# A change to a kernel

A Trainium2 kernel in Tile. Each change is traced through the code before it is run; then its result is given, and at the end why.

## The inputs

From the reference program:

~~~python
D_MODEL = 1024
BATCH = 1
SEQ = 128
DEPTH = 2
DEC_BATCH = 1
DEC_SEQ = 256
PAST_LEN = 128
GRID_W = 64
DN_HEADS = D_MODEL // 128
DN_DK = 128
DN_DV = 128
DN_CHUNK = 64
CONV_K = 3
SC_WIDTH = D_MODEL
ATT_HEADS = D_MODEL // 128
ATT_KV_HEADS = ATT_HEADS // 4
HEAD_DIM = 128
Q_BLOCK = 128
ROPE_THETA = 10000.0
MLP_HIDDEN = 4 * D_MODEL
N_BRANCH = 3
RMS_EPS = 1e-6
IN_SIZES = (DN_HEADS * DN_DK, DN_HEADS * DN_DK, DN_HEADS * DN_DV, DN_HEADS * DN_DV, 2 * DN_HEADS, 2 * DN_HEADS, SC_WIDTH, SC_WIDTH, SC_WIDTH, ATT_HEADS * HEAD_DIM, ATT_KV_HEADS * HEAD_DIM, ATT_KV_HEADS * HEAD_DIM, N_BRANCH * D_MODEL)
IN_TOTAL = sum(IN_SIZES)
kernel_name = "hybrid_flow_prefix_trunk_step"
~~~

The reference program's inputs, by name, type and shape:

~~~text
x_prompt: float32 [1, 128, 1024]
x_sample: float32 [1, 256, 1024]
cache_k: float32 [1, 2, 128, 2, 128]
cache_v: float32 [1, 2, 128, 2, 128]
state_dn: float32 [1, 2, 2, 8, 128, 128]
c: float32 [1, 1024]
c_ctx: float32 [1024]
w_mod: float32 [2, 1024, 6144]
b_mod: float32 [2, 6144]
g_pre_mix: float32 [2, 1024]
g_post_mix: float32 [2, 1024]
g_pre_mlp: float32 [2, 1024]
g_post_mlp: float32 [2, 1024]
w_in: float32 [2, 1024, 11808]
w_conv_dn: float32 [2, 3, 3072]
a_log: float32 [2, 2, 8]
dt_bias: float32 [2, 2, 8]
g_dn_out: float32 [2, 128]
w_conv_sc: float32 [2, 3, 1024]
g_q: float32 [2, 128]
g_k: float32 [2, 128]
w_br_dn: float32 [2, 1024, 1024]
w_br_sc: float32 [2, 1024, 1024]
w_br_att: float32 [2, 1024, 1024]
w_out: float32 [2, 1024, 1024]
w_mlp_up: float32 [2, 1024, 4096]
w_mlp_down: float32 [2, 4096, 1024]
~~~

## The kernel

This version passes the check below. Parts that the changes do not touch are left out, as marked.

~~~python
from contextlib import ExitStack
import numpy as np
import concourse.bass as bass
import concourse.tile as tile
from concourse import mybir
F32 = mybir.dt.float32
F32R = mybir.dt.float32r
AF = mybir.ActivationFunctionType
ALU = mybir.AluOpType
AX = mybir.AxisListType
ADD, SUB, MUL = ALU.add, ALU.subtract, ALU.mult
P = 128
L = 2
H = 8
T = 384
EPS = 1e-6
STREAMS = ((0, 128), (128, 384))
CW = 1088
W_DK, W_DQ, W_DV, W_SB, W_SCG, W_SX, W_MG = 0, 8, 16, 24, 32, 40, 48
W_BRDN, W_BRSC, W_BRATT, W_OUT, W_UP, W_DOWN = 72, 80, 88, 96, 104, 136
NW = 168
SHARE = 4
def build(tc, aps):
    nc = tc.nc
    PE, ACT, DVE, POOL, SP = nc.tensor, nc.scalar, nc.vector, nc.gpsimd, nc.sync
    top = ExitStack()
    const = top.enter_context(tc.tile_pool(name="const", bufs=1))
    wp = top.enter_context(tc.tile_pool(name="wp", bufs=3))
    hp = top.enter_context(tc.tile_pool(name="hp", bufs=1))
    tr = top.enter_context(tc.tile_pool(name="tr", bufs=8))
    sm = top.enter_context(tc.tile_pool(name="sm", bufs=1))
# ... lines 32 to 34 left out
    def trt(name="tr"):
        return tr.tile([P, T], F32, tag="tr", name=name)
    def mmtile():
        return pmm.tile([P, 512], F32, tag="mm", name="mm")
    def axtile():
        return pax.tile([P, 512], F32, tag="ax", name="ax")
    ident = const.tile([P, P], F32, name="ident")
    ones = const.tile([P, P], F32, name="ones")
    utri = const.tile([P, P], F32, name="utri")
    ltri = const.tile([P, P], F32, name="ltri")
    sel = const.tile([P, 3, 3], F32, name="sel")
# ... lines 46 to 52 stand in the diff
    gn = const.tile([P, L, 4, 8], F32, name="gn")
    mod = const.tile([P, L, 6, 2, 8], F32, name="mod")
    gpre = const.tile([P, L, 2, 2, 8], F32, name="gpre")
    gpost = const.tile([P, L, 2, 2, 8], F32, name="gpost")
    cdn = const.tile([P, L, 24, 3], F32, name="cdn")
    csc = const.tile([P, L, 8, 3], F32, name="csc")
    gdn = const.tile([P, L], F32, name="gdn")
    gqc = const.tile([P, L], F32, name="gqc")
    alog = const.tile([P, L, 16], F32, name="alog")
# ... lines 62 to 64 left out
    xt = [hp.tile([P, T], F32, tag=f"xt{k}", name=f"xt{k}") for k in range(8)]
    ot = [hp.tile([P, T], F32, tag=f"ot{k}", name=f"ot{k}") for k in range(8)]
    a_hi = [hp.tile([P, T], F32R, tag=f"ah{k}", name=f"ah{k}") for k in range(8)]
# ... lines 68 to 117 stand in the diff
            DVE.tensor_scalar(out=dg[:, t * P:(t + 1) * P], in0=ident, scalar1=y[:, t:t + 1], scalar2=None, op0=MUL)
        rb = axtile()
        for t in range(3):
            PE.matmul(rb[:, t * P:(t + 1) * P], lhsT=ones, rhs=dg[:, t * P:(t + 1) * P], start=True, stop=True)
# ... lines 122 to 128 stand in the diff
            wh, wl = hi[:, k * P:(k + 1) * P], lo[:, k * P:(k + 1) * P]
            PE.matmul(ps[:, :T], lhsT=wh, rhs=ah, start=first and k == 0, stop=False)
            PE.matmul(ps[:, :T], lhsT=wh, rhs=al, start=False, stop=False)
            PE.matmul(ps[:, :T], lhsT=wl, rhs=ah, start=False, stop=last and k == 7)
            if k in (2, 5):
                slot()
    hacts = list(zip(h_hi, h_lo))
    items = []
    threads = []
    done = set()
# ... lines 139 to 152 stand in the diff
        def run(_):
            while any(n not in done for n in names):
                slot()
        items.append(((), run))
    def DRAIN():
# ... lines 158 to 172 stand in the diff
        def half(kh):
# ... lines 174 to 181 stand in the diff
                        ah = h_hi[kk][:, t * P:(t + 1) * P]
                        al = h_lo[kk][:, t * P:(t + 1) * P]
                        wh, wl = hi[:, k * n:(k + 1) * n], lo[:, k * n:(k + 1) * n]
# ... lines 185 to 193 stand in the diff
    def setup():
        SP.dma_start(csil[:, :, 0:2], aps["cond"])
        for t_, n_ in ((sel, "sel"), (ident, "ident"), (bmod, "bmod"), (gn, "gn")):
            SP.dma_start(t_, aps[n_])
        POOL.memset(csil[:, :, 2:32], 0.0)
# ... lines 199 to 206 stand in the diff
        DVE.tensor_scalar(out=csil[:, :, 0:2], in0=th, scalar1=0.5, scalar2=None, op0=MUL)
    def late_consts():
        for t_, n_ in ((utri, "utri"), (ltri, "ltri"), (delta, "delta"), (rc, "rc"), (rs, "rs"), (cdn, "cdn"),
                       (csc, "csc"), (gdn, "gdn"), (gqc, "gqc")):
# ... lines 211 to 217 stand in the diff
                raw = ch[0]
                if k == 0:
                    st["ps"] = axtile()
                for j in range(4):
                    PE.matmul(st["ps"][32 * j:32 * j + 32, :256], lhsT=csil[:, k, :],
# ... lines 223 to 236 stand in the diff
                DVE.tensor_tensor(out=mod[:, l, piece, c, :].rearrange("p (j b) -> p j b", b=2),
                                  in0=v[:, c], in1=bm, op=ADD)
                i, kind = divmod(piece, 3)
                if kind == 1:
                    DVE.scalar_tensor_tensor(out=gpre[:, l, i, c, :], in0=mod[:, l, piece, c, :], scalar=1.0,
                                             in1=gn[:, l, 2 * i, :], op0=ADD, op1=MUL)
                elif kind == 2:
                    DVE.tensor_tensor(out=gpost[:, l, i, c, :], in0=mod[:, l, piece, c, :],
                                      in1=gn[:, l, 2 * i + 1, :], op=MUL)
        return [([("m", l, piece, k)], run_k(k)) for k in range(8)]
    def make_h(l, i, ps):
        rb = bcast_rsqrt(ps)
        for k in range(8):
            t = trt("ht")
            DVE.tensor_tensor(out=t, in0=rb[:, :T], in1=xt[k], op=MUL)
            for c, (a, b) in enumerate(STREAMS):
                DVE.tensor_scalar(out=t[:, a:b], in0=t[:, a:b], scalar1=gpre[:, l, i, c, k:k + 1],
                                  scalar2=mod[:, l, 3 * i, c, k:k + 1], op0=MUL, op1=ADD)
# ... lines 255 to 266 stand in the diff
        for k in range(8):
            DVE.tensor_tensor(out=ot[k], in0=rb[:, :T], in1=ot[k], op=MUL)
            (DVE if k % 2 else POOL).tensor_tensor(out=xt[k], in0=xt[k], in1=ot[k], op=ADD)
# ... lines 270 to 272 left out
    def layer(l):
        st = {}
# ... lines 275 to 284 left out
                xd = S["xdram"] = dram.tile([P, 8, T], F32, name="xd")
# ... lines 286 to 288 left out
        def open_mixer():
            es = st["es"] = ExitStack()
            mk = lambda n, b=1: es.enter_context(tc.tile_pool(name=n + str(l), bufs=b))
            st["kq"] = mk("kq", 2)
            at = st["at"] = mk("at")
# ... lines 294 to 296 left out
            st["V"] = at.tile([P, 4, 2, P], F32, name="V")
            st["cq"] = at.tile([P, 2, P], F32, name="cq")
            st["sq"] = at.tile([P, 2, P], F32, name="sq")
# ... lines 300 to 307 left out
            POOL.tensor_tensor(out=st["sq"], in0=rs, in1=gq, op=MUL)
            st["bt"] = sm.tile([P, 2, 8, 3], F32, tag="bt", name="bt")
            st["z"] = sm.tile([P, 2, 8, 3], F32, tag="z", name="z")
# ... lines 311 to 387 stand in the diff
            eg = st["egc"] = C("egc")
            ACT.activation(out=eg, in_=gc, func=AF.Exp)
# ... lines 390 to 404 stand in the diff
                DVE.scalar_tensor_tensor(out=dst[:, a:b - 1], in0=src[:, a + 1:b], scalar=w[:, 2:3],
                                         in1=dst[:, a:b - 1], op0=MUL, op1=ADD)
        def evac_qkv(h, which):
# ... lines 408 to 422 stand in the diff
                for t in range(3):
                    PE.transpose(pt[:, t * P:(t + 1) * P], d[:, t * P:(t + 1) * P], ident)
                yield
# ... lines 426 to 433 stand in the diff
                if which > 0:
                    tok = kq.tile([P, 3, P], F32, tag="Kt" if which == 1 else "Vt", name="tok")
                    ACT.copy(tok.rearrange("p t d -> p (t d)"), pt[:, :T])
                    st[("", "Kt", "Vt")[which], h] = tok
# ... lines 438 to 456 stand in the diff
            KT, QT, ssk = st["KT", h], st["QT", h], st["ssk", h]
            gc, egc, bt = sel3(st["gc"], h), sel3(st["egc"], h), st["bt"][:, :, h, :]
            E = W("E", [2, 3, P], 2)
# ... lines 460 to 466 stand in the diff
            bc = lambda v: v.unsqueeze(1).to_broadcast([P, 2, 3])
            DVE.scalar_tensor_tensor(out=cM, in0=bt, scalar=-0.5, in1=bc(rk2), op0=MUL, op1=MUL)
            DVE.scalar_tensor_tensor(out=cV, in0=bt, scalar=0.25, in1=bc(rk), op0=MUL, op1=MUL)
            DVE.tensor_tensor(out=cS, in0=cM, in1=egc, op=MUL)
            yield
            yield
            for d in range(2):
                for t in range(3):
# ... lines 475 to 480 stand in the diff
            pg, pq = axtile(), axtile()
            for t in range(3):
                s = slice(t * P, (t + 1) * P)
# ... lines 484 to 488 left out
            M = W("M", [2, 3, P])
# ... lines 490 to 498 left out
            Mc, Pr, MB = (W(n, [2, 3, 32]) for n in ("Mc", "Pr", "MB"))
            Xc = W("Xc", [2, 3, 32], 2)
            Mr = W("Mr", [3, 32])
            for q in range(4):
                s = slice(32 * q, 32 * q + 32)
                POOL.tensor_copy(Mr[s, :, ::-1], M[s, 1, :, s])
# ... lines 505 to 513 stand in the diff
                POOL.memset(M[s, 0, :, 32 * q:], 0.0)
                POOL.memset(M[s, 1, :, :32 * q + 32], 0.0)
            for d in range(2):
# ... lines 517 to 524 stand in the diff
                DVE.tensor_reduce(out=f6(Xc)[:, :, i], in_=f6(Pr)[:, :, 0:i + 1], axis=AX.X, op=ADD)
                if i > 10 or i % 2 == 0:
                    yield
            st["dn", h] = (E, cS, cV, M, Xc)
        def delta_b(h):
            dn = st["dn"]
            W = lambda n, s, b=1: dn.tile([P] + s, F32, tag=n, name=n, bufs=b)
            E, cS, cV, M, Xc = st["dn", h]
            KT, QT, Kt, Vt, ssq = (st[n, h] for n in ("KT", "QT", "Kt", "Vt", "ssq"))
# ... lines 534 to 543 left out
            first, prompt, second = ((0, 1), (1, 2)), ((0, 0), (1, 0)), ((0, 2), (1, 1))
# ... lines 545 to 577 left out
            def solve(ps_):
# ... lines 579 to 587 left out
                for it in range(3):
# ... lines 589 to 595 left out
                    src = Y
# ... lines 597 to 606 left out
            S1 = W("S1", [2, P])
            for j, (d, t) in enumerate(first):
                DVE.scalar_tensor_tensor(out=S1[:, d, :], in0=S0[:, d, :], scalar=egl[:, d, t:t + 1],
# ... lines 610 to 617 stand in the diff
                yield
            po = axtile()
            for t in range(3):
# ... lines 621 to 623 left out
                if t:
                    for d in range(2):
                        Sx = S0 if (d, t) in first else S1
                        PE.matmul(s, lhsT=Qe[:, d, t - 1, :], rhs=Sx[:, d, :], start=False, stop=d == 1)
# ... lines 628 to 642 stand in the diff
                s = slice(t * P, (t + 1) * P)
                DVE.scalar_tensor_tensor(out=od[:, s], in0=po[:, s], scalar=r[:, t:t + 1],
                                         in1=sg[:, t, (h % 2) * P:(h % 2 + 1) * P], op0=MUL, op1=MUL)
            yield
            yield
            pt = axtile()
            for t in range(3):
                PE.transpose(pt[:, t * P:(t + 1) * P], od[:, t * P:(t + 1) * P], ident)
            yield
# ... lines 652 to 678 stand in the diff
                for hh in range(2):
                    PE.transpose(ps2[:, hh * P:(hh + 1) * P], qv[:, hh, :], ident)
# ... lines 681 to 702 stand in the diff
                    spawn(attn_tile(h, t, box), ("att", l, h, t))
                    yield
                    yield
# ... lines 706 to 708 left out
        def attn_tile(h, t, box):
            at = st["at"]
            hh, kv = h % 2, h // 4
            sc = st["qsc", h // 2][:, t, hh:hh + 1]
# ... lines 713 to 735 left out
        def attn_pv(h, box):
            kv = h // 4
# ... lines 738 to 740 left out
            po = axtile()
# ... lines 742 to 748 left out
        def evac_sc(f, which):
            def run(ps):
                kq = st["kq"]
# ... lines 752 to 803 stand in the diff
            FM(l, W_SB + f, hacts, evac_sc(f, 2))
        def qgroup(g):
            TM("q", l, g, 256, evac_q(g))
# ... lines 807 to 815 left out
        used, fi = 0, 0
        for h in range(9):
# ... lines 818 to 829 left out
                JOIN(("db", l, h - 1))
            if h < 8:
                if h < 7:
# ... lines 833 to 868 stand in the diff
        def evac_up(k):
# ... lines 870 to 878 stand in the diff
            w = W_DOWN + 4 * m + 2 * hf
            box = {}
            def run(j):
                def go(ch):
                    if j == 0:
# ... lines 884 to 897 stand in the diff
            for k in range(16):
                FM(l, W_UP + 16 * hf + k, hacts, evac_up(k))
# ... lines 900 to 907 stand in the diff
                residual(False)
                for k in range(8):
                    SP.dma_start(aps["y"][:, k, :], xt[k])
# ... lines 911 to 925 stand in the diff
    c = {"ident": np.eye(P, dtype=np.float32)}
    c["utri"] = (i[:, None] <= i[None, :]).astype(np.float32)
    c["ltri"] = (i[:, None] >= i[None, :]).astype(np.float32)
# ... lines 929 to 932 left out
    delta = np.zeros((P, 2, 3, 32), np.float32)
# ... lines 934 to 972 left out
    dq, dk, dv, dg, db, da, sb, scg, sx, aq, ak, av, mg = np.split(
        w, np.cumsum([1024, 1024, 1024, 1024, 16, 16, 1024, 1024, 1024, 1024, 256, 256]), axis=2)
# ... lines 975 to 986 left out
def kernel(**inputs):
# ... lines 988 to 990 left out
    arrays = {f"in_{k}": v for k, v in layout(inputs).items()}
    aps = {k[3:]: nc.dram_tensor(k, v.shape, mybir.dt.from_np(v.dtype), kind="ExternalInput").ap()
           for k, v in arrays.items()}
# ... lines 994 to 1000 stand in the diff
    return (y[:P].reshape(1, P, 1024), y[P:].reshape(1, 256, 1024),
            r["out_nk"].reshape(1, L, P, 2, P), r["out_nv"].reshape(1, L, P, 2, P),
            np.ascontiguousarray(r["out_ns"].transpose(0, 3, 1, 2, 4)).reshape(1, L, 2, 8, P, P))
~~~

## The check

Each version is built for the chip and then run in the instruction-level simulator with its race detector on. The run must end, and the outputs must be finite and agree with the reference within bounds. A version can fail by a data race, a semaphore race, a deadlock, NaN or inf, wrong values, a read of memory that it has not written, or a refusal by the build. The simulator fills memory that was never written with NaN and refuses most reads of bytes that still belong to an earlier tile. Tile gives a tile its slot at its first write; tiles of one tag take their slots in the order in which the code first writes them, while other ready work may be reordered; a deadlock over slots is found when the kernel is built.

## Change 1, to the kernel above

~~~diff
--- before.py
+++ after.py
@@ -46,7 +46,8 @@
     delta = const.tile([P, 2, 3, 32], F32, name="delta")
     rc = const.tile([P, 2, P], F32, name="rc")
     rs = const.tile([P, 2, P], F32, name="rs")
-    mhalf = const.tile([P, 48], F32, name="mhalf")
+    mhalf = const.tile([P, 6], F32, name="mhalf")
+    junk = const.tile([P, P], F32, name="junk")
     xe = const.tile([P, 2, 3, P], F32, name="xe")
     csil = const.tile([P, 8, 32], F32, name="csil")
     bmod = const.tile([P, L, 6, 8], F32, name="bmod")
@@ -68,50 +69,90 @@
     a_lo = [hp.tile([P, T], F32R, tag=f"al{k}", name=f"al{k}") for k in range(8)]
     aacts = list(zip(a_hi, a_lo))
     S = {}
-    fetched = {}
-    def fetch(key):
+    order, raws, parts = [], {}, {}
+    pipe = {"cur": -1, "dma": 0, "hi": 0, "lo": 0, "free": 0}
+    RAW, AHEAD = 3, 2
+    def chunk_source(key):
         kind = key[0]
         if kind == "w":
-            src, n = aps["wf"][key[1], key[2]], 1024
-        elif kind == "q":
-            src, n = aps["wq"][key[1], key[2], key[3]], 1024
-        elif kind == "g":
-            src, n = aps["wdg"][key[1], key[2], key[3]], 1024
-        elif kind == "k":
-            src, n = aps["wkv"][key[1], key[2], key[3]], 1088
-        else:
-            src, n = aps["wmod"][key[1], key[2], key[3]], 1024
-        raw = wp.tile([P, CW], F32, tag="wr", name="wr")
-        SP.dma_start(raw[:, :n], src)
-        if kind == "m":
-            fetched[key] = raw
-            return
-        hi = wp.tile([P, CW], F32R, tag="wh", name="wh")
-        lo = wp.tile([P, CW], F32R, tag="wl", name="wl")
-        ACT.copy(hi[:, :n], raw[:, :n])
-        S["nw"] = S.get("nw", 0) + 1
-        eng = POOL if SHARE and S["nw"] % SHARE == 0 else DVE
-        eng.tensor_tensor(out=lo[:, :n], in0=raw[:, :n], in1=hi[:, :n].bitcast(F32), op=SUB)
-        fetched[key] = (hi, lo)
-    def rsqrt(src, n, tag):
-        y = sm.tile([P, n], F32, tag=tag + "y", name=tag + "y", bufs=2)
+            return aps["wf"][key[1], key[2]], 1024
+        name = {"q": "wq", "g": "wdg", "k": "wkv", "m": "wmod"}[kind]
+        return aps[name][key[1], key[2], key[3]], 1088 if kind == "k" else 1024
+    def pipe_load():
+        while pipe["dma"] < min(len(order), pipe["free"] + RAW):
+            c = pipe["dma"]
+            src, n = chunk_source(order[c])
+            raws[c] = wp.tile([P, CW], F32, tag="wr", name="wr")
+            SP.dma_start(raws[c][:, :n], src)
+            pipe["dma"] += 1
+    def pipe_split():
+        for stage in ("hi", "lo"):
+            while pipe[stage] < len(order) and order[pipe[stage]][0] == "m":
+                if stage == "lo" or pipe["hi"] == pipe["lo"]:
+                    pipe[stage] += 1
+                    if stage == "hi":
+                        pipe["lo"] += 1
+                else:
+                    break
+        if pipe["lo"] < pipe["hi"]:
+            c = pipe["lo"]
+            n = chunk_source(order[c])[1]
+            hi, lo = parts[c]
+            S["nw"] = S.get("nw", 0) + 1
+            eng = POOL if SHARE and S["nw"] % SHARE == 0 else DVE
+            eng.tensor_tensor(out=lo[:, :n], in0=raws.pop(c)[:, :n], in1=hi[:, :n].bitcast(F32), op=SUB)
+            pipe["lo"] += 1
+            pipe["free"] += 1
+            return True
+        if pipe["hi"] < min(pipe["dma"], pipe["cur"] + AHEAD + 1):
+            c = pipe["hi"]
+            n = chunk_source(order[c])[1]
+            parts[c] = (wp.tile([P, CW], F32R, tag="wh", name="wh"), wp.tile([P, CW], F32R, tag="wl", name="wl"))
+            ACT.copy(parts[c][0][:, :n], raws[c][:, :n])
+            pipe["hi"] += 1
+            return True
+        return False
+    def pipe_take(c):
+        pipe["cur"] = c
+        pipe_load()
+        if order[c][0] == "m":
+            pipe["free"] += 1
+            return raws.pop(c)
+        while pipe["lo"] <= c:
+            pipe_split()
+            pipe_load()
+        return parts.pop(c)
+    def newton(y, src, n, tag):
         t = sm.tile([P, n], F32, tag=tag + "t", name=tag + "t", bufs=2)
-        POOL.tensor_tensor(out=y, in0=src, in1=mhalf[:, :n], op=ALU.pow)
         DVE.tensor_tensor(out=t, in0=y, in1=y, op=MUL)
         DVE.tensor_tensor(out=t, in0=t, in1=src, op=MUL)
         DVE.tensor_scalar(out=t, in0=t, scalar1=-0.5, scalar2=1.5, op0=MUL, op1=ADD)
         DVE.tensor_tensor(out=y, in0=y, in1=t, op=MUL)
+    def rsqrt(src, n, tag):
+        y = sm.tile([P, n], F32, tag=tag + "y", name=tag + "y", bufs=3)
+        POOL.tensor_tensor(out=y, in0=src, in1=mhalf[:, :n], op=ALU.pow)
+        yield
+        newton(y, src, n, tag)
         return y
-    def stats(src, k, ps):
+    def rsqrt_now(src, n, tag):
+        y = sm.tile([P, n], F32, tag=tag + "y", name=tag + "y", bufs=3)
+        POOL.tensor_tensor(out=y, in0=src, in1=mhalf[:, :n], op=ALU.pow)
+        newton(y, src, n, tag)
+        return y
+    def square(src):
         sq = trt("sq")
         ACT.activation(out=sq, in_=src, func=AF.Square)
+        return sq
+    def stat_mm(sq, k, ps):
         for t in range(3):
             PE.matmul(ps[:, 0:3], lhsT=sq[:, t * P:(t + 1) * P], rhs=sel[:, t, :],
                       start=k == 0 and t == 0, stop=k == 7 and t == 2)
+    def stats(src, k, ps):
+        stat_mm(square(src), k, ps)
     def bcast_rsqrt(ps):
         ms = sm.tile([P, 3], F32, tag="n_ms", name="n_ms", bufs=2)
         DVE.tensor_scalar(out=ms, in0=ps[:, 0:3], scalar1=EPS, scalar2=None, op0=ADD)
-        y = rsqrt(ms, 3, "n_")
+        y = rsqrt_now(ms, 3, "n_")
         dg = trt("dg")
         ACT.mul(dg[:, 0:P], ident, y[:, 0:1])
         for t in (1, 2):
@@ -122,7 +163,7 @@
         return rb
     def split(k, src):
         ACT.copy(a_hi[k], src)
-        POOL.tensor_tensor(out=a_lo[k], in0=src, in1=a_hi[k].bitcast(F32), op=SUB)
+        (POOL, DVE)[k % 2].tensor_tensor(out=a_lo[k], in0=src, in1=a_hi[k].bitcast(F32), op=SUB)
     def fm_mm(ps, w, acts, first=True, last=True):
         hi, lo = w
         for k, (ah, al) in enumerate(acts):
@@ -139,14 +180,16 @@
     def X(fn, *a):
         items.append(((), lambda _: fn(*a)))
     def slot():
+        pipe_split()
+        pipe_load()
         for th in list(threads):
             try:
                 next(th[0])
             except StopIteration:
                 threads.remove(th)
                 done.add(th[1])
-    def spawn(gen, name=None):
-        threads.append((gen, name))
+    def spawn(gen, name=None, front=False):
+        threads.insert(0 if front else len(threads), (gen, name))
     def START(name, gen, *a):
         items.append(((), lambda _: spawn(gen(*a), name)))
     def JOIN(*names):
@@ -158,15 +201,16 @@
         def run(_):
             while threads:
                 slot()
+            pipe_load()
         items.append(((), run))
     def G(keys, fn):
         items.append((tuple(keys), fn))
     def FM(l, row, acts, evac):
         def run(ch):
             ps = mmtile()
-            fm_mm(ps, ch[0], acts)
-            evac(ps)
+            fm_mm(ps, ch[0], acts() if callable(acts) else acts)
             slot()
+            spawn(evac(ps), front=True)
         G([("w", l, row)], run)
     def TM(kind, l, g, n, evac):
         st = {}
@@ -174,8 +218,10 @@
             def run(ch):
                 hi, lo = ch[0]
                 if kh == 0:
-                    st["ps"] = [mmtile() for _ in range(3)]
+                    st["ps"] = []
                 for t in range(3):
+                    if kh == 0:
+                        st["ps"].append(mmtile())
                     ps = st["ps"][t]
                     for k in range(4):
                         kk = kh * 4 + k
@@ -185,9 +231,9 @@
                         PE.matmul(ps[:, :n], lhsT=ah, rhs=wh, start=kk == 0, stop=False)
                         PE.matmul(ps[:, :n], lhsT=ah, rhs=wl, start=False, stop=False)
                         PE.matmul(ps[:, :n], lhsT=al, rhs=wh, start=False, stop=kk == 7)
+                    slot()
                     if kh == 1:
-                        evac(t, ps)
-                    slot()
+                        spawn(evac(t, ps), front=True)
             return run
         G([(kind, l, g, 0)], half(0))
         G([(kind, l, g, 1)], half(1))
@@ -199,8 +245,8 @@
         POOL.memset(mhalf, -0.5)
         POOL.memset(ones, 1.0)
         POOL.memset(xe, 0.0)
-        th = const.tile([P, 8, 2], F32, name="cth")
-        cr = const.tile([P, 8, 2], F32, name="craw")
+        th = trt("cth")[:, 0:16].rearrange("p (k c) -> p k c", c=2)
+        cr = trt("craw")[:, 0:16].rearrange("p (k c) -> p k c", c=2)
         DVE.tensor_copy(cr, csil[:, :, 0:2])
         ACT.activation(out=th, in_=cr, func=AF.Tanh, scale=0.5)
         DVE.scalar_tensor_tensor(out=th, in0=th, scalar=1.0, in1=cr, op0=ADD, op1=MUL)
@@ -211,7 +257,7 @@
             SP.dma_start(t_, aps[n_])
         for t_, n_ in ((alog, "alog"), (dtb, "dtb")):
             SP.dma_start(t_, aps[n_].partition_broadcast(P))
-    def modpiece(l, piece):
+    def modpiece(l, piece, slots=True):
         st = {}
         def run_k(k):
             def run(ch):
@@ -223,14 +269,21 @@
                               rhs=raw[:, j * 256:(j + 1) * 256], start=k == 0, stop=k == 7,
                               tile_position=(0, 32 * j))
                 if k == 7:
-                    done()
+                    if slots:
+                        spawn(finish())
+                    else:
+                        for _ in finish():
+                            pass
             return run
-        def done():
+        def finish():
+            yield
             row = trt("modrow")
             ACT.copy(row[:, :256], st["ps"][:, :256])
+            yield
             ps = axtile()
             for b in range(2):
                 PE.transpose(ps[:, b * P:(b + 1) * P], row[:, b * P:(b + 1) * P], ident)
+            yield
             v = ps[:, 0:256].rearrange("p (b j c) -> p c j b", b=2, j=4)
             bm = bmod[:, l, piece, :].rearrange("p (j b) -> p j b", b=2)
             for c in range(2):
@@ -255,12 +308,14 @@
             ACT.copy(h_hi[k], t)
             POOL.tensor_tensor(out=h_lo[k], in0=t, in1=h_hi[k].bitcast(F32), op=SUB)
     def post_evac(l, i, f, src):
-        if f == 0:
-            S["ss"] = axtile()
-        stats(src, f, S["ss"])
+        sq = square(src)
         for c, (a, b) in enumerate(STREAMS):
             DVE.tensor_scalar(out=ot[f][:, a:b], in0=src[:, a:b], scalar1=gpost[:, l, i, c, f:f + 1],
                               scalar2=None, op0=MUL)
+        yield
+        if f == 0:
+            S["ss"] = axtile()
+        stat_mm(sq, f, S["ss"])
     def residual(want_stats):
         rb = bcast_rsqrt(S["ss"])
         ps = axtile() if want_stats else None
@@ -311,77 +366,85 @@
         def rope(dst, t1, u):
             d, a, b = (v.rearrange("p n (x h m) -> p n x h m", x=2, h=2) for v in (dst, t1, u))
             for hf in range(2):
-                for n in range(dst.shape[1]):
-                    DVE.tensor_tensor(out=d[:, n, :, hf], in0=a[:, n, :, hf], in1=b[:, n, :, 1 - hf], op=ADD)
+                DVE.tensor_tensor(out=d[:, :, :, hf], in0=a[:, :, :, hf], in1=b[:, :, :, 1 - hf], op=ADD)
+        pair = lambda v: v[:, :256].rearrange("p (n d) -> p n d", n=2)
         def evac_k(t, ps):
             at = st["at"]
-            ss = at.tile([P, 2], F32, tag="kss", name="kss", bufs=2)
+            ss = at.tile([P, 2], F32, tag="kss", name="kss", bufs=3)
             for kv in range(2):
-                junk = trt("junk")
-                ACT.activation(out=junk[:, :P], in_=ps[:, kv * P:(kv + 1) * P], func=AF.Square,
-                               accum_out=ss[:, kv:kv + 1])
+                ACT.activation(out=junk, in_=ps[:, kv * P:(kv + 1) * P], func=AF.Square, accum_out=ss[:, kv:kv + 1])
+            ACT.activation(out=st["bt"][:, :, :, t], in_=ps[:, 256:272].rearrange("p (d h) -> p d h", d=2),
+                           func=AF.Tanh, scale=0.5)
             DVE.tensor_scalar(out=ss, in0=ss, scalar1=1.0 / P, scalar2=EPS, op0=MUL, op1=ADD)
-            r = rsqrt(ss, 2, "k_")
+            r = yield from rsqrt(ss, 2, "k_")
             kn = trt("kn")
-            knv = kn[:, :256].rearrange("p (n d) -> p n d", n=2)
+            knv = pair(kn)
             for kv in range(2):
                 DVE.scalar_tensor_tensor(out=knv[:, kv], in0=ps[:, kv * P:(kv + 1) * P], scalar=r[:, kv:kv + 1],
                                          in1=st["gkb"], op0=MUL, op1=MUL)
-            ACT.activation(out=st["bt"][:, :, :, t], in_=ps[:, 256:272].rearrange("p (d h) -> p d h", d=2),
-                           func=AF.Tanh, scale=0.5)
+            yield
             if t == 0:
                 SP.dma_start(aps["nk"][l], knv)
-                src = knv
             else:
-                t1 = trt("kt1")
-                u = trt("ku")
-                t1v, uv = (v[:, :256].rearrange("p (n d) -> p n d", n=2) for v in (t1, u))
+                t1v, uv = pair(trt("kt1")), pair(trt("ku"))
                 POOL.tensor_tensor(out=t1v, in0=knv, in1=rc[:, t - 1:t, :].to_broadcast([P, 2, P]), op=MUL)
                 DVE.tensor_tensor(out=uv, in0=knv, in1=rs[:, t - 1:t, :].to_broadcast([P, 2, P]), op=MUL)
+                yield
                 rope(knv, t1v, uv)
-                src = knv
+                yield
             ps2 = axtile()
             for kv in range(2):
-                PE.transpose(ps2[:, kv * P:(kv + 1) * P], src[:, kv, :], ident)
-            p2 = ps2[:, :256].rearrange("p (n d) -> p n d", n=2)
+                PE.transpose(ps2[:, kv * P:(kv + 1) * P], knv[:, kv, :], ident)
+            yield
+            p2 = pair(ps2)
             if t == 0:
                 ACT.mul(st["KTp"], p2, gqc[:, l:l + 1])
             else:
                 ACT.copy(st["KTs"][:, :, t * P:(t + 1) * P], p2)
+            done.add(("KT", l, t))
         def evac_v(t, ps):
-            ACT.copy(st["V"][:, t], ps[:, :256].rearrange("p (n d) -> p n d", n=2))
+            ACT.copy(st["V"][:, t], pair(ps))
             DVE.tensor_tensor(out=st["z"][:, :, :, t], in0=ps[:, 256:272].rearrange("p (d h) -> p d h", d=2),
                               in1=dtb[:, l, :].rearrange("p (d h) -> p d h", d=2), op=ADD)
             if t == 0:
+                yield
                 SP.dma_start(aps["nv"][l], st["V"][:, 0])
+            elif t == 2:
+                yield
+                spawn(gates())
         def gates():
             C = lambda n: sm.tile([P, 48], F32, tag=n, name=n)
             z = st["z"].rearrange("p d h t -> p (d h t)")
             bt = st["bt"].rearrange("p d h t -> p (d h t)")
             DVE.tensor_scalar(out=bt, in0=bt, scalar1=1.0, scalar2=None, op0=ADD)
             e, s, w, a = C("ge"), C("gs"), C("gw"), C("ga")
+            ea = sm.tile([P, 16], F32, name="gea")
+            ACT.activation(out=ea, in_=alog[:, l, :], func=AF.Exp)
             ACT.activation(out=e, in_=z, func=AF.Abs)
             ACT.activation(out=e, in_=e, func=AF.Exp, scale=-1.0)
+            yield
             DVE.tensor_scalar(out=s, in0=e, scalar1=2.0, scalar2=None, op0=ADD)
             DVE.reciprocal(out=s, in_=s)
             DVE.tensor_tensor(out=s, in0=s, in1=e, op=MUL)
             DVE.tensor_tensor(out=w, in0=s, in1=s, op=MUL)
             DVE.tensor_scalar(out=a, in0=w, scalar1=1.0 / 17, scalar2=None, op0=MUL)
+            yield
             for c in (15, 13, 11, 9, 7, 5, 3):
                 DVE.scalar_tensor_tensor(out=a, in0=a, scalar=1.0 / c, in1=w, op0=ADD, op1=MUL)
+            yield
             DVE.scalar_tensor_tensor(out=a, in0=a, scalar=1.0, in1=s, op0=ADD, op1=MUL)
             DVE.tensor_scalar(out=w, in0=z, scalar1=0.0, scalar2=None, op0=ALU.max)
             DVE.scalar_tensor_tensor(out=a, in0=a, scalar=2.0, in1=w, op0=MUL, op1=ADD)
-            ea = sm.tile([P, 16], F32, name="gea")
-            ACT.activation(out=ea, in_=alog[:, l, :], func=AF.Exp)
             g = sm.tile([P, 16, 3], F32, name="gg")
             DVE.scalar_tensor_tensor(out=g, in0=a.rearrange("p (x t) -> p x t", t=3), scalar=-1.0,
                                      in1=ea.unsqueeze(2).to_broadcast([P, 16, 3]), op0=MUL, op1=MUL)
+            yield
             gf = g.rearrange("p x t -> p (x t)")
             ps = axtile()
             PE.matmul(ps[:, 0:24], lhsT=utri, rhs=gf[:, 0:24], start=True, stop=True)
             PE.matmul(ps[:, 24:48], lhsT=ltri, rhs=gf[:, 24:48], start=True, stop=True)
             PE.matmul(ps[:, 48:96], lhsT=ones, rhs=gf, start=True, stop=True)
+            yield
             gc, dl, gl = C("gc"), C("dl"), C("gl")
             DVE.tensor_copy(gc, ps[:, 0:48])
             DVE.tensor_tensor(out=dl, in0=ps[:, 48:96], in1=gc, op=SUB)
@@ -390,15 +453,19 @@
             ACT.activation(out=dl, in_=dl, func=AF.Exp)
             ACT.activation(out=gl, in_=ps[:, 48:96], func=AF.Exp)
             st["gc"], st["edl"], st["egl"] = gc, dl, gl
+            yield
             ps2 = axtile()
             PE.transpose(ps2[:48, :P], gc, ident)
+            yield
             row = trt("grow")
             ACT.copy(row[:48, :P], ps2[:48, :P])
             scr = dram.tile([48, P], F32, name="scr")
+            yield
             SP.dma_start(scr, row[:48, :P])
             st["scr"] = scr
-        def conv(src, w, dst, c0):
+        def conv(src, w, dst):
             ACT.mul(dst, src, w[:, 1:2])
+            yield
             for a, b in STREAMS:
                 DVE.scalar_tensor_tensor(out=dst[:, a + 1:b], in0=src[:, a:b - 1], scalar=w[:, 0:1],
                                          in1=dst[:, a + 1:b], op0=MUL, op1=ADD)
@@ -408,15 +475,13 @@
             def run(ps):
                 kq = st["kq"]
                 c = trt("c")
-                conv(ps[:, :T], cdn[:, l, 8 * which + h, :], c, 0)
+                yield from conv(ps[:, :T], cdn[:, l, 8 * which + h, :], c)
+                yield
                 th = trt("th")
                 ACT.activation(out=th, in_=c, func=AF.Tanh, scale=0.5)
+                yield
                 d = trt("vt") if which == 2 else kq.tile([P, T], F32, tag=("QT", "KT")[which], name="QK")
                 DVE.scalar_tensor_tensor(out=d, in0=th, scalar=1.0, in1=c, op0=ADD, op1=MUL)
-                spawn(rest(d))
-            def rest(d):
-                kq = st["kq"]
-                yield
                 yield
                 yield
                 pt = axtile()
@@ -426,8 +491,7 @@
                 if which < 2:
                     ss = kq.tile([P, 3], F32, tag="ssq" if which == 0 else "ssk", name="ss")
                     for t in range(3):
-                        junk = trt("junk")
-                        ACT.activation(out=junk[:, :P], in_=pt[:, t * P:(t + 1) * P], func=AF.Square,
+                        ACT.activation(out=junk, in_=pt[:, t * P:(t + 1) * P], func=AF.Square,
                                        accum_out=ss[:, t:t + 1])
                     st[("QT", "KT")[which], h] = d
                     st[("ssq", "ssk")[which], h] = ss
@@ -438,19 +502,21 @@
             return run
         def evac_dg(g):
             def run(t, ps):
-                kq = st["kq"]
                 if t == 0:
-                    st["sg", g] = kq.tile([P, 3, 256], F32, tag="sg", name="sg", bufs=1)
+                    st["sg_", g] = st["kq"].tile([P, 3, 256], F32, tag="sg", name="sg", bufs=1)
                 th = trt("gth")
                 ACT.activation(out=th[:, :256], in_=ps[:, :256], func=AF.Tanh, scale=0.5)
-                DVE.scalar_tensor_tensor(out=st["sg", g][:, t, :], in0=th[:, :256], scalar=1.0, in1=ps[:, :256],
+                yield
+                DVE.scalar_tensor_tensor(out=st["sg_", g][:, t, :], in0=th[:, :256], scalar=1.0, in1=ps[:, :256],
                                          op0=ADD, op1=MUL)
+                if t == 2:
+                    st["sg", g] = st["sg_", g]
             return run
         sel3 = lambda v, h: v.rearrange("p (d h t) -> p d h t", d=2, h=8)[:, :, h, :]
         def rows(h):
             return st["scr"].rearrange("(d h t) f -> d h t f", d=2, h=8)[:, h]
         def delta_a(h):
-            while any((n, h) not in st for n in ("KT", "QT", "Vt")):
+            while "scr" not in st or any((n, h) not in st for n in ("KT", "QT", "Vt")):
                 yield
             dn = st["dn"]
             W = lambda n, s, b=1: dn.tile([P] + s, F32, tag=n, name=n, bufs=b)
@@ -460,7 +526,7 @@
             SP.dma_start(E.rearrange("p d t f -> p d (t f)"), rows(h).rearrange("d t f -> d (t f)").partition_broadcast(P))
             kk = W("kk", [3], 2)
             DVE.tensor_scalar(out=kk, in0=ssk, scalar1=4 * EPS, scalar2=None, op0=ADD)
-            rk = rsqrt(kk, 3, "rk_")
+            rk = yield from rsqrt(kk, 3, "rk_")
             rk2 = W("rk2", [3], 2)
             DVE.reciprocal(out=rk2, in_=kk)
             cM, cS, cV = W("cM", [2, 3], 2), W("cS", [2, 3], 2), W("cV", [2, 3], 2)
@@ -475,6 +541,7 @@
                     ACT.activation(out=E[:, d, t, :], in_=E[:, d, t, :], func=AF.Abs, bias=gc[:, d, t:t + 1],
                                    scale=-1.0)
             ACT.activation(out=E, in_=E, func=AF.Exp, scale=-1.0)
+            yield
             yield
             while h and ("nt", l, h - 1) not in done:
                 yield
@@ -505,9 +572,8 @@
             for q in range(4):
                 s = slice(32 * q, 32 * q + 32)
                 POOL.tensor_copy(Mc[s, 0], M[s, 0, :, s])
-            DVE.stream_shuffle(out=Mc[:, 1], in_=Mr, mask=list(range(31, -1, -1)))
             POOL.tensor_copy(Pr, delta)
-            DVE.tensor_copy(Xc[:, :, :, 0], delta[:, :, :, 0])
+            yield
             yield
             for q in range(4):
                 s = slice(32 * q, 32 * q + 32)
@@ -517,8 +583,10 @@
                 sg = 1 if d == 0 else -1
                 POOL.affine_select(out=E[:, d], in_=E[:, d], compare_op=ALU.is_ge, fill=0.0, base=0,
                                    pattern=[[0, 3], [sg, P]], channel_multiplier=-sg)
-            yield
+            DVE.stream_shuffle(out=Mc[:, 1], in_=Mr, mask=list(range(31, -1, -1)))
+            DVE.tensor_copy(Xc[:, :, :, 0], delta[:, :, :, 0])
             f6 = lambda v: v.rearrange("p d t c -> p (d t) c")
+            yield
             for i in range(1, 32):
                 DVE.stream_shuffle(out=f6(MB)[:, :, 0:i], in_=f6(Mc)[:, :, 0:i], mask=[i] * 32)
                 DVE.tensor_tensor(out=f6(Pr)[:, :, 0:i], in0=f6(MB)[:, :, 0:i], in1=f6(Xc)[:, :, 0:i], op=MUL)
@@ -610,8 +678,8 @@
                                          in1=pS[:, j * P:(j + 1) * P], op0=MUL, op1=ADD)
             so = trt("so")
             ACT.copy(so[:, :2 * P], pS[:, 2 * P:4 * P])
+            yield
             SP.dma_start(aps["ns"][l, h].rearrange("p d f -> p (d f)"), so[:, :2 * P])
-            yield
             yield from kstate(second, S1)
             yield from solve(second)
             while ("sg", h // 2) not in st:
@@ -628,15 +696,12 @@
             yield
             ro = W("ro", [3], 2)
             for t in range(3):
-                junk = trt("junk")
-                ACT.activation(out=junk[:, :P], in_=po[:, t * P:(t + 1) * P], func=AF.Square,
-                               accum_out=ro[:, t:t + 1])
+                ACT.activation(out=junk, in_=po[:, t * P:(t + 1) * P], func=AF.Square, accum_out=ro[:, t:t + 1])
             eq = W("eq", [3], 2)
             DVE.tensor_scalar(out=eq, in0=ssq, scalar1=EPS * P, scalar2=4 * EPS * EPS * P, op0=MUL, op1=ADD)
             yield
             DVE.scalar_tensor_tensor(out=ro, in0=ro, scalar=1.0 / P, in1=eq, op0=MUL, op1=ADD)
-            r = rsqrt(ro, 3, "ro_")
-            yield
+            r = yield from rsqrt(ro, 3, "ro_")
             od = trt("od")
             sg = st["sg", h // 2]
             for t in range(3):
@@ -652,27 +717,20 @@
             DVE.tensor_scalar(out=ot[h], in0=pt[:, :T], scalar1=gdn[:, l:l + 1], scalar2=0.5, op0=MUL, op1=MUL)
         def evac_q(g):
             def run(t, ps):
-                at = st["at"]
                 if t == 0:
-                    st["qss", g] = at.tile([P, 3, 2], F32, tag="qss", name="qss", bufs=2)
+                    st["qss", g] = st["at"].tile([P, 3, 2], F32, tag="qss", name="qss", bufs=4)
                 ss = st["qss", g]
                 for hh in range(2):
-                    junk = trt("junk")
-                    ACT.activation(out=junk[:, :P], in_=ps[:, hh * P:(hh + 1) * P], func=AF.Square,
+                    ACT.activation(out=junk, in_=ps[:, hh * P:(hh + 1) * P], func=AF.Square,
                                    accum_out=ss[:, t, hh:hh + 1])
-                q = trt("q")
-                qv = q[:, :256].rearrange("p (n d) -> p n d", n=2)
-                pv = ps[:, :256].rearrange("p (n d) -> p n d", n=2)
+                qv, pv = pair(trt("q")), pair(ps)
                 if t == 0:
                     ACT.copy(qv, pv)
                 else:
-                    u = trt("qu")
-                    uv = u[:, :256].rearrange("p (n d) -> p n d", n=2)
+                    uv = pair(trt("qu"))
                     DVE.tensor_tensor(out=qv, in0=pv, in1=st["cq"][:, t - 1:t, :].to_broadcast([P, 2, P]), op=MUL)
                     DVE.tensor_tensor(out=uv, in0=pv, in1=st["sq"][:, t - 1:t, :].to_broadcast([P, 2, P]), op=MUL)
                     rope(qv, qv, uv)
-                spawn(rest(t, qv))
-            def rest(t, qv):
                 yield
                 yield
                 ps2 = axtile()
@@ -681,22 +739,25 @@
                 yield
                 for hh in range(2):
                     ACT.copy(ot[2 * g + hh][:, t * P:(t + 1) * P], ps2[:, hh * P:(hh + 1) * P])
-                if t == 2:
-                    attn_scale(g)
+                if t < 2:
+                    return
+                at = st["at"]
+                ms = at.tile([P, 6], F32, tag="qms", name="qms", bufs=2)
+                DVE.tensor_scalar(out=ms, in0=ss.rearrange("p t n -> p (t n)"), scalar1=1.0 / P, scalar2=EPS,
+                                  op0=MUL, op1=ADD)
+                r = yield from rsqrt(ms, 6, "q_")
+                sc = at.tile([P, 3, 2], F32, tag="qsc", name="qsc", bufs=4)
+                DVE.tensor_scalar(out=sc.rearrange("p t n -> p (t n)"), in0=r, scalar1=P ** -0.5, scalar2=None,
+                                  op0=MUL)
+                st["qsc", g] = sc
             return run
-        def attn_scale(g):
-            at = st["at"]
-            ss = st["qss", g].rearrange("p t n -> p (t n)")
-            ms = at.tile([P, 6], F32, tag="qms", name="qms", bufs=2)
-            DVE.tensor_scalar(out=ms, in0=ss, scalar1=1.0 / P, scalar2=EPS, op0=MUL, op1=ADD)
-            r = rsqrt(ms, 6, "q_")
-            sc = at.tile([P, 3, 2], F32, tag="qsc", name="qsc", bufs=2)
-            DVE.tensor_scalar(out=sc.rearrange("p t n -> p (t n)"), in0=r, scalar1=P ** -0.5, scalar2=None, op0=MUL)
-            st["qsc", g] = sc
         def attn():
+            while any(("KT", l, t) not in done for t in range(3)):
+                yield
             for h in range(8):
                 while ("qsc", h // 2) not in st:
                     yield
+                yield
                 box = {"PT": st["at"].tile([P, 3, 256], F32, tag="PT", name="PT", bufs=2),
                        "PT0": st["at"].tile([P, P], F32, tag="PT0", name="PT0", bufs=2)}
                 for t in range(3):
@@ -752,52 +813,67 @@
                 if which == 0:
                     c = st["scx"] = kq.tile([P, T], F32, tag="scx", name="scx", bufs=1)
                     ACT.copy(c, ps[:, :T])
+                    yield
                 elif which == 1:
                     p = trt("scp")
                     DVE.tensor_tensor(out=p, in0=ps[:, :T], in1=st["scx"], op=MUL)
+                    yield
                     c = st["scc"] = kq.tile([P, T], F32, tag="scc", name="scc", bufs=1)
-                    conv(p, csc[:, l, f, :], c, 0)
+                    yield from conv(p, csc[:, l, f, :], c)
                 else:
                     y = trt("scy")
                     DVE.tensor_tensor(out=y, in0=ps[:, :T], in1=st["scc"], op=MUL)
-                    split(f, y)
+                    yield
+                    ACT.copy(a_hi[f], y)
+                    yield
+                    POOL.tensor_tensor(out=a_lo[f], in0=y, in1=a_hi[f].bitcast(F32), op=SUB)
             return run
         def evac_mg(f, keep=False):
             def run(ps):
-                kq = st["kq"]
-                th = st["gth", f] = xt[f] if keep else kq.tile([P, T], F32, tag="mg", name="mgth", bufs=2)
+                th = st["gth", f] = xt[f] if keep else trt("mgth")
                 ACT.activation(out=th, in_=ps[:, :T], func=AF.Tanh, scale=0.5)
+                yield
             return run
-        def evac_y(f, first):
+        def evac_y(f, first, last=False):
             def run(ps):
                 th, mix = st["gth", f], xt[f]
                 if first:
                     DVE.scalar_tensor_tensor(out=mix, in0=th, scalar=1.0, in1=ps[:, :T], op0=ADD, op1=MUL)
+                    return
+                DVE.scalar_tensor_tensor(out=th, in0=th, scalar=1.0, in1=ps[:, :T], op0=ADD, op1=MUL)
+                if last and f == 7:
+                    DVE.tensor_tensor(out=mix, in0=mix, in1=th, op=ADD)
                 else:
-                    DVE.scalar_tensor_tensor(out=th, in0=th, scalar=1.0, in1=ps[:, :T], op0=ADD, op1=MUL)
+                    yield
                     POOL.tensor_tensor(out=mix, in0=mix, in1=th, op=ADD)
+                    yield
+                if last:
+                    hi, lo = st["m"][f]
+                    ACT.mul(hi, mix, 0.5)
+                    if f < 7:
+                        yield
+                    DVE.scalar_tensor_tensor(out=lo, in0=mix, scalar=0.5, in1=hi.bitcast(F32), op0=MUL, op1=SUB)
+                    yield
+                    SP.dma_start(xt[f], S["xdram"][:, f, :])
             return run
-        def split_mix(f):
-            DVE.tensor_scalar(out=xt[f], in0=xt[f], scalar1=0.5, scalar2=None, op0=MUL)
-            split(f, xt[f])
+        st_m = lambda: st["m"]
         if l == 0:
             X(setup)
             X(pre0)
-            items.extend(modpiece(0, 1) + modpiece(0, 0))
+            items.extend(modpiece(0, 1, False) + modpiece(0, 0, False))
             X(late_consts)
         X(pre_h)
         X(open_mixer)
         TM("k", l, 0, 272, evac_k)
         TM("k", l, 1, 272, evac_v)
-        X(gates)
         def qkv(h):
             FM(l, W_DK + h, hacts, evac_qkv(h, 1))
             FM(l, W_DQ + h, hacts, evac_qkv(h, 0))
             FM(l, W_DV + h, hacts, evac_qkv(h, 2))
-        def merge(f, wrow, br, first):
+        def merge(f, wrow, br, first, last=False):
             if not first:
                 FM(l, W_MG + 8 * br + f, hacts, evac_mg(f))
-            FM(l, wrow + f, aacts, evac_y(f, first))
+            FM(l, wrow + f, aacts, evac_y(f, first, last))
         def scf(f):
             FM(l, W_SCG + f, hacts, evac_sc(f, 0))
             FM(l, W_SX + f, hacts, evac_sc(f, 1))
@@ -833,36 +909,31 @@
                     used += 3
                     qkv(h + 1)
                 JOIN(("da", l, h))
+        def close_dn():
+            st["es"].close()
+            es = st["es"] = ExitStack()
+            mp = es.enter_context(tc.tile_pool(name=f"mlp{l}", bufs=1))
+            st["m"] = [(mp.tile([P, T], F32R, tag=f"uh{k}", name=f"uh{k}"),
+                        mp.tile([P, T], F32R, tag=f"ul{k}", name=f"ul{k}")) for k in range(8)]
+            st["u"] = list(aacts) + st["m"]
         DRAIN()
-        spread = modpiece(l, 2) + modpiece(l, 3) + modpiece(l, 4)
+        X(close_dn)
         for f in range(8):
             X(lambda f=f: split(f, ot[f]))
-        m2 = list(spread)
+        m2 = modpiece(l, 2) + modpiece(l, 3) + modpiece(l, 4)
         def more(n):
             for _ in range(min(n, len(m2))):
                 items.append(m2.pop(0))
         for f in range(8):
-            merge(f, W_BRDN, 0, False)
+            merge(f, W_BRDN, 0, False, True)
             more(2)
         for f in range(8):
-            X(split_mix, f)
-        def reload_x():
-            for k in range(8):
-                SP.dma_start(xt[k], S["xdram"][:, k, :])
-        X(reload_x)
-        for f in range(8):
-            FM(l, W_OUT + f, aacts, lambda ps, f=f: post_evac(l, 0, f, ps[:, :T]))
+            FM(l, W_OUT + f, st_m, lambda ps, f=f: post_evac(l, 0, f, ps[:, :T]))
             more(1)
-        def open_mlp():
-            st["es"].close()
-            es = st["es2"] = ExitStack()
-            mp = es.enter_context(tc.tile_pool(name=f"mlp{l}", bufs=1))
-            st["u"] = list(aacts) + [(mp.tile([P, T], F32R, tag=f"uh{k}", name=f"uh{k}"),
-                                      mp.tile([P, T], F32R, tag=f"ul{k}", name=f"ul{k}")) for k in range(8)]
+        DRAIN()
         def mid():
             make_h(l, 1, residual(True))
         X(mid)
-        X(open_mlp)
         m2 = modpiece(l, 5)
         if l + 1 < L:
             m2 += modpiece(l + 1, 1) + modpiece(l + 1, 0)
@@ -870,9 +941,12 @@
             def run(ps):
                 r, u = trt("relu"), trt("u2")
                 ACT.activation(out=r, in_=ps[:, :T], func=AF.Relu)
+                yield
                 DVE.tensor_tensor(out=u, in0=ps[:, :T], in1=r, op=MUL)
+                yield
                 hi, lo = st["u"][k]
                 ACT.copy(hi, u)
+                yield
                 POOL.tensor_tensor(out=lo, in0=u, in1=hi.bitcast(F32), op=SUB)
             return run
         def down(m, hf):
@@ -884,14 +958,17 @@
                         box["ps"] = mmtile()
                     ps = box["ps"]
                     fm_mm(ps, ch[0], st["u"][8 * j:8 * j + 8], j == 0, j == 1)
+                    slot()
                     if j == 1:
-                        if hf == 0:
-                            ACT.copy(ot[m], ps[:, :T])
-                        else:
-                            DVE.tensor_tensor(out=ot[m], in0=ps[:, :T], in1=ot[m], op=ADD)
-                            post_evac(l, 1, m, ot[m])
-                    slot()
+                        spawn(evac(ps), front=True)
                 return go
+            def evac(ps):
+                if hf == 0:
+                    ACT.copy(ot[m], ps[:, :T])
+                    return
+                DVE.tensor_tensor(out=ot[m], in0=ps[:, :T], in1=ot[m], op=ADD)
+                yield
+                yield from post_evac(l, 1, m, ot[m])
             for j in range(2):
                 G([("w", l, w + j)], run(j))
         for hf in range(2):
@@ -900,8 +977,9 @@
                 more(1)
             for m in range(8):
                 down(m, hf)
+        DRAIN()
         def end():
-            st["es2"].close()
+            st["es"].close()
             if l + 1 < L:
                 S["pre"] = residual(True)
             else:
@@ -911,15 +989,11 @@
         X(end)
     for l in range(L):
         layer(l)
-    order = [key for keys, _ in items for key in keys]
-    nxt = used = 0
-    ahead = 2
+    order.extend(key for keys, _ in items for key in keys)
+    c = 0
     for keys, fn in items:
-        used += len(keys)
-        while nxt < min(len(order), used + ahead):
-            fetch(order[nxt])
-            nxt += 1
-        fn([fetched.pop(k) for k in keys])
+        fn([pipe_take(c + i) for i in range(len(keys))])
+        c += len(keys)
     top.close()
 def constants():
     i = np.arange(P)
@@ -994,7 +1068,7 @@
     for k, s in OUTS.items():
         aps[k] = nc.dram_tensor(f"out_{k}", s, F32, kind="ExternalOutput").ap()
     with tile.TileContext(nc) as tc:
-        with tc.manual_schedule(engines={mybir.EngineType.PE}):
+        with tc.manual_schedule():
             build(tc, aps)
     r = run_bass_kernel_spmd(nc, [arrays], core_ids=[0]).results[0]
     y = r["out_y"].transpose(2, 1, 0).reshape(T, 1024)
~~~

### Trace

1. Hunks in order.
- Consts: `mhalf` goes 48 to 6 columns, and a one-buffer `junk` is added.
- `fetch` becomes `pipe_load/pipe_split/pipe_take` over tags `wr`, `wh`, `wl`.
- `rsqrt` becomes a generator; `rsqrt_now`, `square` and `stat_mm` are new.
- `split` alternates POOL and DVE. `slot()` also drives the pipe, and `spawn` gains `front`.
- `FM`/`TM` spawn evacuations after a `slot()`. `TM` allocates its `mm` tiles per t.
- `cth`/`craw` move to tag `tr`. `modpiece` gets a `finish` generator, `post_evac` a yield.
- `rope` merges n. `evac_k/v/q/qkv/dg/sc/mg/y/up`, `gates` and `conv` become generators, and `mgth` moves to `tr`.
- `delta_a` moves a shuffle and `Xc` column 0; `delta_b` moves yields.
- `close_dn` opens the mlp pool early with `st["m"]`, and `evac_y(last)` writes it. DRAINs are added.
- `manual_schedule()` loses its engine set, so presumably every engine keeps code order.

2. Under code order everywhere, can a tile's first write wait on a reader emitted later on the same engine? This is the central deadlock question, so the rings are counted below.

3. `wr`, 3 slots. `while pipe["dma"] < min(len(order), pipe["free"] + RAW)`: at start chunks 0, 1 and 2 load. Chunk 3 loads only once `free` is 1, which for a "w" chunk is set after the `lo` subtraction is emitted. For an "m" chunk `free` rises in `pipe_take` before the matmuls, but that call's `pipe_load` has already run and the modpiece `run` has no slot, so its matmuls are emitted before the next load. Could `w2` be freed while `m1` is untaken? Yes: `hi` skips an "m". Then `free` counts 2 released and chunk 4 has the released slot of `w2`; only two raws plus `m1` remain live. No excess.

4. Can `pipe_take` spin? On taking c, all c earlier chunks are freed, so `dma` reaches at least c+1. `hi` is bounded by `cur + 3`, so c is eligible. `hi` passes an "m" only when `hi == lo`, moving both, so `lo` never sits on one behind `hi`. The loop ends.

5. `wh`/`wl`, 3 slots: with AHEAD 2 the live parts are cur, cur+1 and cur+2. The slot taken for cur+2 belonged to cur-1, whose matmuls were emitted in the previous item. Closed by `pipe["cur"] + AHEAD + 1`.

6. `mm` tiles. The pool size is left out; three is the least that `TM` needs. In `TM("k")`, the evacuation of t=0 runs step 1 (squares) in t=1's slot and step 2 (`kn`, the last ps read) in t=2's. `TM("v")` t=0 then reuses that tile. `evac_k(1)` step 2 comes in v's t=0 slot, before v's t=1 write, and `evac_k(2)` step 2 in v's t=1 slot, before v's t=2. That order of steps and first writes makes this fit. For `FM` then `TM`, conv's last ps read is at step 2, before t=2 is allocated.

7. `tr`, 8 slots. Worst in `evac_k`: t=1 and t=2 each hold `kn`, `kt1`, `ku` (6), plus `kn` of t=0 makes 7. In qkv, `c`, `th` and `vt` of adjacent FMs overlap to about 4, with `od` and `so` added. `mgth` lives from the BR item's first slot until `evac_y` adds it into `mix`, about two slots into the next MG item. What attention tiles hold is left out, so the mixer total cannot be formed.

8. Does W_OUT read `st["m"][7]` before it is written? After BRDN f=7, `spawn(evac_y)` is front. The two modpiece items have no slot. W_OUT f=0 runs k=0..2, then a slot: `th`, `mix`, `hi`, `lo` are all emitted in that step, because f=7 skips the yields. The k=7 read follows. For f=6, four steps are needed and MG 7 plus BRDN 7 give six slots. Ordered. `xt[f]` reloads after `lo` has read `mix`.

9. Hidden `u[15]`: `evac_up` needs four steps. `down(0)` j=0 gives three slots and j=1's k=2 slot the fourth; the k=7 read is later.

10. `scx` and `scc`: `scc` finishes in the third slot of the SB item, before `evac_sc(f,2)` reads it. But `evac_sc(f,2)` itself takes three steps. If a BRSC item followed SB 7 directly, k=7 would read `a_lo[7]` after only two slots. The item order around it (807 to 829) is left out; an MG item between gives three slots. Open, not established.

11. Stats: `S["ss"]` opens at f=0, `stat_mm(f)` runs in step 2 during the next item, and f=7's runs in `DRAIN()` before `mid`. The bank is that tile's own. Piece 4's `finish` also drains there, so `gpre[l,1]` is ready.

12. Names and gates: `gates` spawns from `evac_v(2)`, after every `bt` and `z` write. `delta_a` waits for `"scr" in st`, and `attn` for `("KT", l, t)`. `sg` is published at t=2. `sg` keeps `bufs=1`, so g+1's first DVE write must follow the reads of g; the placement of those TM items is unseen.

13. `KT`/`QT`, bufs 2: `JOIN(("db", l, h - 1))` precedes `qkv(h + 1)`, so the slot's old readers are emitted first. `M` is gated by `("nt", l, h-1)`.

14. Operands: merged `rope` has n step 128 and x step 64, count 2, which collapse into one dimension of 4. `mhalf[:, :n]` needs 2, 3 or 6. `junk` is written by ACT only, in the printed lines. `Mc[:, 1]` and `Xc[..., 0]` are written before `for i in range(1, 32)`. `lo` in `evac_y` is DVE on SBUF.

15. Space: `junk` adds 512 B; `mg` with two 1536 B slots goes away. `close_dn` closes the mixer pools before opening 16 × 1536 B. Growth is small.

16. PSUM `ax`: evacuations now hold tiles in threads beside delta and attention threads. The pool size and attention tiles are left out, so a live count above the pool, which could deadlock under full code order, cannot be confirmed.

17. Weighing: no printed line yields a fault. The riskiest new access is W_OUT's read of `st["m"][7]`, closed by `if f < 7: yield`. The remaining risk is a slot deadlock on `ax` or `tr`, or on `sg`, then the `a_lo[7]` order. The forecast is a pass, with deadlock the likeliest failure.

Verdict before the run: it passes the check (chance of passing: 64 in 100).

### Result

The version passed the check.

## Why change 1 passed

A near version read memory that it had not written, or went out of bounds:

~~~text
RuntimeError: Attempt to read data for sbuf tensor uh7_7551 (id: 988) accessed memory that's potentially conflicting with
  - KTs_419 (line 351, 
~~~

From that version to this one:

~~~diff
--- before.py
+++ after.py
@@ -842,11 +842,15 @@
                     return
                 DVE.scalar_tensor_tensor(out=th, in0=th, scalar=1.0, in1=ps[:, :T], op0=ADD, op1=MUL)
-                yield
-                POOL.tensor_tensor(out=mix, in0=mix, in1=th, op=ADD)
+                if last and f == 7:
+                    DVE.tensor_tensor(out=mix, in0=mix, in1=th, op=ADD)
+                else:
+                    yield
+                    POOL.tensor_tensor(out=mix, in0=mix, in1=th, op=ADD)
+                    yield
                 if last:
-                    yield
                     hi, lo = st["m"][f]
                     ACT.mul(hi, mix, 0.5)
-                    yield
+                    if f < 7:
+                        yield
                     DVE.scalar_tensor_tensor(out=lo, in0=mix, scalar=0.5, in1=hi.bitcast(F32), op0=MUL, op1=SUB)
                     yield
~~~

The deciding place is the first W_OUT item. Its `fm_mm` reads `st["m"][7]` at k=7 and calls `slot()` only at `if k in (2, 5)`, so the thread of BRDN f=7 gets two steps before that read. The two modpiece items in between call no slot.

In the near version that thread yielded after `th`, after the POOL add and after `ACT.mul(hi, mix, 0.5)`. Step 1 gave `th`, step 2 gave `mix`; `hi` needed step 3 and `lo` step 4, both after the k=7 matmuls in code order. The message says that the read of `uh7_7551` met bytes conflicting with `KTs_419`, a tile of the mixer pools that `close_dn` closes before opening `uh7`. The reader is not named; it is likely the k=7 matmul of W_OUT f=0.

Here `if last and f == 7:` does the add on DVE without a yield, and `if f < 7:` drops the yield between `hi` and `lo`. All four writes are emitted in the k=2 slot, ahead of k=7. For f=6, four steps fit in the six slots of MG 7 and BRDN 7.

The deciding rule comes from the code and the check's terms: a read emitted before the tile's first write can meet bytes that still belong to an earlier tile.

On a chip. No chip run of this version is shown, and a pass in the simulator leaves that open.

The trace in hindsight. Step 8 decided it; its slot counts hold for f=7 and f=6.

Step 17 is false where it says the access is "closed by `if f < 7: yield`". With that edit alone `th` and `mix` would still end steps 1 and 2, and `hi` would come in the third slot, after k=7. It is the branch `if last and f == 7:` that is needed.

Step 7 counts one too many in `evac_k`: the last reads of `kn` of t=0 are emitted in v's t=0 slot, two slots before t=2 takes `kt1` and `ku`, so 6 are live there in code order, not 7.

Step 2 rested on a guess about `manual_schedule()`. Steps 6, 7, 10, 12 and 16 left parts on omitted lines: the sizes of the `mm` and `ax` pools, the attention tiles, the order behind SB 7 and the reuse of `sg`. The pass settles for the simulator that none of these deadlocked or gave a failing read; it does not show the margins.

To carry over. When evacuations become generators stepped by `slot()`, count the slots between the last producer's spawn and its first consumer's read, and compare them with the yields before each write, especially for the last tile of a list of inputs.
